# A change to a kernel

A Trainium2 kernel in raw Bass for eight cores. Each change is traced through the code before it is run; then its result is given, and at the end why.

## The inputs

From the reference program:

~~~python
D_MODEL = 1024
BATCH = 8
SEQ = 2048
DEPTH = 1
DEC_BATCH = 128
DEC_SEQ = 1
PAST_LEN = 16384
D_A = D_MODEL // 2
G_A = 4
GC_A = D_A // G_A
WINDOWS = (2, 4, 8, 16)
POOL_BUF = max(WINDOWS) - 1
D_B = D_MODEL // 2
G_B = 4
C_B = D_B // G_B
CHUNK = 128
D_IN = 2 * D_A + 3 * D_B + 2 * D_MODEL
EPS = 1e-6
def setup_inputs(seed: int = 0) -> dict:
    key = jax.random.key(seed)
    ks = jax.random.split(key, 24)
    f = jnp.float32
    nrm = lambda k, s, sc: jax.random.normal(k, s, f) * sc
    return {
        "x_prompt": nrm(ks[0], (BATCH, SEQ, D_MODEL), 1.0),
        "x_sample": nrm(ks[1], (DEC_BATCH, DEC_SEQ, D_MODEL), 1.0),
        "state_pool": nrm(ks[2], (DEPTH, DEC_BATCH, POOL_BUF, D_A), 0.6),
        "c_prompt": nrm(ks[3], (BATCH, D_MODEL), 1.0),
        "c_sample": nrm(ks[4], (DEC_BATCH, D_MODEL), 1.0),
        "w_ada": nrm(ks[5], (DEPTH, D_MODEL, 3 * D_MODEL), 0.5 * D_MODEL ** -0.5),
        "b_ada": nrm(ks[6], (DEPTH, 3 * D_MODEL), 0.02),
        "norm_gain": 1.0 + nrm(ks[7], (DEPTH, D_MODEL), 0.05),
        "w_in": nrm(ks[8], (DEPTH, D_MODEL, D_IN), D_MODEL ** -0.5),
        "pool_w": nrm(ks[9], (DEPTH, G_A, GC_A, GC_A), GC_A ** -0.5),
        "pool_b": nrm(ks[10], (DEPTH, G_A, GC_A), 0.02),
        "pool_scale": 1.0 + nrm(ks[11], (DEPTH, D_A), 0.1),
        "sgu_ln_g": 1.0 + nrm(ks[12], (DEPTH, D_B), 0.05),
        "sgu_ln_b": nrm(ks[13], (DEPTH, D_B), 0.02),
        "sgu_w": nrm(ks[14], (DEPTH, G_B, CHUNK, CHUNK), CHUNK ** -0.5),
        "sgu_b": 1.0 + nrm(ks[15], (DEPTH, G_B, CHUNK), 0.1),
        "w_branch_a": nrm(ks[16], (DEPTH, D_A, D_MODEL), D_A ** -0.5),
        "w_branch_b": nrm(ks[17], (DEPTH, D_B, D_MODEL), D_B ** -0.5),
        "w_out": nrm(ks[18], (DEPTH, D_MODEL, D_MODEL), D_MODEL ** -0.5),
        "final_gain": 1.0 + nrm(ks[19], (D_MODEL,), 0.05),
    }
~~~

## The kernel

This version passes the check below. Parts that the changes do not touch are left out, as marked.

~~~python
import numpy as np
import concourse.bass as bass
import concourse.mybir as mybir
from concourse.bass_utils import run_bass_kernel_spmd
F32, BF16 = mybir.dt.float32, mybir.dt.bfloat16
AF = mybir.ActivationFunctionType
ALU = mybir.AluOpType
D = 1024
T = 2048
NS = 16
DA = 512
DIN = 4608
PBUF = 15
EPS = 1e-6
WINDOWS = (2, 4, 8, 16)
C_A, C_GA, C_U, C_V, C_GB, C_MA, C_MB = 0, 512, 1024, 1536, 2048, 2560, 3584
NCOL = NS + T
PIECES = ((0, 414), (414, 828), (828, 1240), (1240, 1652), (1652, 2064))
PCOL = 414
SAMPLE = 16
K_SHIFT, K_SCALE, K_NG, K_PB, K_PSC, K_LNG, K_LNB, K_W00, K_INVC, K_ALL = 0, 8, 16, 24, 28, 32, 36, 40, 44, 108
NC_MOD, NC_GATE = 17, 33
SBUF_BASE = 16512
SBUF_LIMIT = 229344
O_HT = SBUF_BASE
O_XHI = O_HT + 8 * NCOL * 2
O_C = O_XHI + 8 * D * 4
O_UG = O_C + 8 * NCOL * 2
O_SGA = O_UG + 4 * NCOL * 2
O_RING = O_SGA + 4 * NCOL * 2
N_SLOT, SLOT = 7, 8192
O_CONST = O_RING + N_SLOT * SLOT
TEMP = 14464
O_TEMP = SBUF_LIMIT - TEMP
WEIGHTS = ("scale0", "scale1", "shift0", "shift1", "a", "v", "u", "gb", "ga",
           "ma0", "mb0", "bab0", "ma1", "mb1", "bab1", "gate0", "gate1", "out0", "out1")
class Count:
    def __init__(self):
        self.total, self.place = {}, {}
    def up(self, sem, key, by=1):
        self.total[sem] = self.total.get(sem, 0) + by
        self.place[sem, key] = self.total[sem]
        return by
    def at(self, sem, key):
        return self.place.get((sem, key), 1)
class Waits:
    def __init__(self, engine):
        self.engine, self.passed = engine, {}
    def wait_ge(self, sem, value):
        if self.passed.get(sem.name, 0) < value:
            self.engine.wait_ge(sem, value)
            self.passed[sem.name] = value
# ... lines 53 to 61 left out
    for half in range(2):
# ... lines 63 to 68 left out
def emit(count):
    nc = bass.Bass("TRN2", target_bir_lowering=False)
    def din(name, shape, dt=F32):
        return nc.dram_tensor(name, list(shape), dt, kind="ExternalInput").ap()
    def dout(name, shape, dt=F32):
        return nc.dram_tensor(name, list(shape), dt, kind="ExternalOutput").ap()
# ... lines 75 to 101 left out
    def sb(name, shape, dt, at):
        return nc.alloc_sbuf_tensor_at(name, list(shape), dt, offset=at)
# ... lines 104 to 108 left out
    mergedT = sb("mergedT", [128, 8, NCOL], BF16, O_C)
# ... lines 110 to 113 left out
    x_out = ([sb(f"xlo{t}", [128, D], F32, O_HT + t * 4096) for t in range(8)] + x_in[8:16]
             + [sb("xouts", [NS, D], F32, O_SGA + 8192)])
    slot_of = {}
    for n, name in enumerate(WEIGHTS):
        at_ = O_RING + (n % N_SLOT) * SLOT
# ... lines 119 to 125 left out
    def const(name, shape, dt):
        n = {F32: 4, BF16: 2}[dt]
        for d_ in shape[1:]:
            n *= d_
        here = off[0]
        off[0] += (n + 31) // 32 * 32
        assert off[0] <= O_TEMP, (name, off[0] - O_TEMP)
        return sb(name, shape, dt, here)
# ... lines 134 to 167 left out
    s_smp = sb("s_smp", [128, 4, NS], F32, O_TEMP + 1024)
    s_mid = [sb(f"s_mid{i}", [128, 4, 128], F32, O_TEMP + 2048 + i * 2048) for i in range(2)]
    W_PT = 1040
    pt = [sb(f"pt{i}", [128, W_PT], F32, O_TEMP + 6144 + i * 4160) for i in range(2)]
    sma = [sb(f"sma{i}", [128, PCOL], BF16, O_TEMP + i * 832) for i in range(3)]
    smb = [sb(f"smb{i}", [128, PCOL], BF16, O_TEMP + 2496 + i * 832) for i in range(3)]
    gate_s = sb("gate_s", [NC_GATE, D], F32, O_TEMP + 4992)
    gateB = sb("gateB", [128, D], F32, O_TEMP + 9088)
    bg = sb("bg", [NC_GATE, D], F32, O_TEMP + 9088)
    ones_g = sb("ones_g", [NC_GATE, 128], F32, O_TEMP + 13184)
    fg_bc = sb("fg_bc", [128, D], F32, O_UG)
    jk = sb("jk", [128, D], BF16, O_UG + 4096)
    gated = [sb(f"gated{i}", [128, 512], F32, O_SGA + i * 2048) for i in range(4)]
    banks = [nc.alloc_psum_tensor(f"pbk{i}", [128, 512], F32) for i in range(8)]
    S = {}
    def s(name):
        if name not in S:
            S[name] = nc.alloc_semaphore(name)
        return S[name]
    up, at = count.up, count.at
    w_ada_v = w_ada.rearrange("(k p) n -> p k n", p=128)
    w_in_v = w_in.rearrange("(k p) n -> p k n", p=128)
    w_out_v = w_out.rearrange("(k p) n -> p k n", p=128)
    w_ba_v = w_ba.rearrange("(k p) n -> p k n", p=128)
    w_bb_v = w_bb.rearrange("(k p) n -> p k n", p=128)
    w_from = {"scale0": w_ada_v[:, 0:4, D:2 * D], "scale1": w_ada_v[:, 4:8, D:2 * D],
              "shift0": w_ada_v[:, 0:4, 0:D], "shift1": w_ada_v[:, 4:8, 0:D],
              "gate0": w_ada_v[:, :, 2 * D:2 * D + 512], "gate1": w_ada_v[:, :, 2 * D + 512:3 * D],
              "out0": w_out_v[:, :, 0:512], "out1": w_out_v[:, :, 512:D]}
    for name, col in (("a", C_A), ("v", C_V), ("u", C_U), ("gb", C_GB), ("ga", C_GA), ("ma0", C_MA), ("ma1", C_MA + 512),
                      ("mb0", C_MB), ("mb1", C_MB + 512)):
        w_from[name] = w_in_v[:, :, col:col + 512]
    w_last = {"scale0": ("mod", "scale"), "scale1": ("mod", "scale"), "shift0": ("mod", "shift"), "shift1": ("mod", "shift"),
              "a": ("a", 3, 4), "v": ("v", SAMPLE), "u": ("u", 3, 4), "gb": ("gb", 3, 4), "ga": ("ga", 3, 4),
              "ma0": ("ma", 3, 4), "mb0": ("mb", 3, 4), "bab0": ("bb", 3, 4), "ma1": ("ma", 7, 4), "mb1": ("mb", 7, 4)}
    order = [("const", "first"), ("c",)]
    order += [("W", n) for n in ("scale0", "scale1", "shift0", "shift1", "a", "v")]
    for t in (0, 1, 2, 3, SAMPLE):
        order += [("X", t), ("root", t, t + 1), ("xn", t)]
    order += [("T", 0), ("T", "s"), ("mod", "scale"), ("mod", "shift"), ("E", 0), ("E", "s"), ("a", 0)]
    for b in range(4):
        if b == 3:
            order += [("a", 3), ("a", 4), ("const", "rest")]
        for i in range(4):
            t = 4 * b + i
            if b == 0:
                order += [("X", t + 4), ("root", t + 4, t + 5), ("xn", t + 4)]
                order += [("T", 1), ("E", 1)] if i == 3 else []
# ... lines 216 to 231 left out
    def next_step(wanted):
        return [steps.pop(0)] if wanted and steps else []
# ... lines 234 to 239 left out
    for g in range(4):
        for p in range(5):
            order += ([("sgu", g, p)] if g and p < 4 else []) + [("gb", g, p)] + next_step(p == 4)
        if g == 0:
            order += [("W", "mb1")]
    for g in range(4):
        for p in range(5):
            order += [("ga", g, p)] + next_step(True)
        if g == 0:
            order += [("W", "bab1")]
    assert not steps
    for half in range(2):
        for p in range(5):
            for i in range(4 * half, 4 * half + 4):
                order += [("merge", i, p)]
            if (half, p) == (0, 0):
                order += [("W", "gate0")]
            if (half, p) == (1, 0):
                order += [("W", "gate1"), ("W", "out0"), ("W", "out1")]
            if (half, p) == (1, 2):
                order += [("gate", "rows")]
            if (half, p) == (1, 3):
                order += [("gate", "spread")]
    outs = [8, 9, 10, 11, 12, 13, 14, 15, SAMPLE, 0, 1, 2, 3, 4, 5, 6, 7]
    for n, t in enumerate(outs):
        order += [("out", t)] + ([("fin", outs[n - 2])] if n > 1 else []) + ([("root2", outs[n - 1])] if n > 0 else [])
    order += [("root2", outs[-1]), ("fin", outs[-2]), ("fin", outs[-1])]
    x_order = [k[1] for k in order if k[0] == "X" and k[1] < SAMPLE]
    rows = {t: 128 for t in range(16)} | {SAMPLE: NS}
    gb_order = [k[1:] for k in order if k[0] == "gb"]
    m_order = [k[1:] for k in order if k[0] == "merge"]
    v_order = [k[1] for k in order if k[0] == "v"]
    s_order = [k[1:] for k in order if k[0] == "sgu" and k[1] != "s"]
    bank_of = {}
    def by_dve(t):
        return outs.index(t) % 2 == 1 or t == outs[-1]
    def columns(t):
        return slice(0, NS) if t == SAMPLE else slice(NS + t * 128, NS + (t + 1) * 128)
    def last_block(p):
        return (PIECES[p][1] - 1 - NS) // 512
    def x_rows(t):
        return xs if t == SAMPLE else xp[t * 128:(t + 1) * 128, :]
    def pe_program(e):
        pe = Waits(e)
        held = [None] * 8
        n_bank = [0]
        def bank(key, sem, by):
            j = n_bank[0] % 8
            n_bank[0] += 1
            if held[j]:
                pe.wait_ge(s(held[j][0]), at(*held[j]))
            held[j], bank_of[key] = (sem, by), banks[j]
            return banks[j]
        def wait_weights(name):
            if name == "v":
                pe.wait_ge(s("d_v_low"), 16)
            pe.wait_ge(s("d_" + name), at("d_" + name, 1))
        def wait_h(b):
            for q in range(b + 1):
                pe.wait_ge(s("hD"), at("hD", (q, 5)))
                pe.wait_ge(s("hA"), at("hA", (q, 7)))
        def feature_major(key, name, j, p, sem, by):
            bk, (c0, c1), w = bank(key, sem, by), PIECES[p], slot_of[name]
            wait_weights(name)
            for k in range(8):
                ins = e.matmul(bk[:, 0:c1 - c0], w[:, k, j * 128:(j + 1) * 128], hT[:, k, c0:c1], start=k == 0, stop=k == 7)
            ins.then_inc(s("bank"), up("bank", key))
        for stage, *at_ in order:
            if stage == "T" and at_[0] == "s":
                bk = bank(("T", "s"), "hS", 0)
                pe.wait_ge(s("ident_b"), at("ident_b", 0))
                pe.wait_ge(s("xn"), at("xn", SAMPLE))
                o = bk[:, :].bitcast(BF16)
                for k in range(8):
                    ins = e.transpose(o[:, k * NS:(k + 1) * NS], xn_s[:, k * 128:(k + 1) * 128], ident_b[0:NS, 0:NS])
                ins.then_inc(s("xT"), up("xT", SAMPLE))
            elif stage == "T":
                b = at_[0]
                views = []
                for q in range(4):
                    bk = bank(("T", b, q), "hD" if q < 3 else "hA", (b, (1, 3, 5, 7)[q]))
                    views.append(bk[:, :].bitcast(BF16))
                pe.wait_ge(s("ident_b"), at("ident_b", 0))
                for i in range(4):
                    t = 4 * b + i
                    pe.wait_ge(s("xn"), at("xn", t))
                    for k in range(8):
                        c0 = (k % 2) * 512 + i * 128
                        ins = e.transpose(views[k // 2][:, c0:c0 + 128], xn[x_order.index(t) % 8][:, k * 128:(k + 1) * 128], ident_b[:, :])
                    ins.then_inc(s("xT"), up("xT", t))
            elif stage == "mod":
                which = at_[0]
                bk = bank(("mod", which), "s1" if which == "scale" else "shift", 0)
                pe.wait_ge(s("silu_c"), at("silu_c", 0))
                wait_weights(which + "0")
                wait_weights(which + "1")
# ... lines 336 to 346 left out
            elif stage == "v":
                t = at_[0]
                P = rows[t]
# ... lines 350 to 377 left out
            elif stage == "sgu" and at_[0] == "s":
                bk = bank(("sgu", "s"), "s_p", 0)
                pe.wait_ge(s("vn"), at("vn", SAMPLE))
                pe.wait_ge(s("const"), at("const", "all"))
                for g in range(4):
                    ins = e.matmul(bk[:, g * NS:(g + 1) * NS], vn_s[:, g * 128:(g + 1) * 128], Dg[:, g, :], start=True, stop=True)
                ins.then_inc(s("bank"), up("bank", ("sgu", "s")))
            elif stage == "sgu":
                g, b = at_
                bk = bank(("sgu", g, b), "s_mid", (g, b))
                pe.wait_ge(s("vn"), at("vn", 4 * b + 3))
                pe.wait_ge(s("const"), at("const", "all"))
                for i in range(4):
                    ins = e.matmul(bk[:, i * 128:(i + 1) * 128], vn[:, 4 * b + i, g * 128:(g + 1) * 128], WtT[:, g, :], start=True, stop=True)
# ... lines 392 to 395 left out
            elif stage == "ga":
# ... lines 397 to 399 left out
                bk = bank(("pool_w", g, p), "ya", (g, p))
                pe.wait_ge(s("pooled"), at("pooled", (g, 0)))
                pe.wait_ge(s("pooled"), at("pooled", (g, 1)))
                e.matmul(bk[:, 0:c1 - c0], pool_w_bf[:, g, :], apool[:, g, c0:c1], start=True, stop=True).then_inc(
                    s("bank"), up("bank", ("pool_w", g, p)))
            elif stage == "merge":
# ... lines 406 to 412 left out
                bk = bank(("ba", i, p), "t1", (i, p))
                pe.wait_ge(s("ya"), at("ya", (3, p)))
                for c in range(4):
                    ins = e.matmul(bk[:, 0:c1 - c0], w[:, 0, c, j * 128:(j + 1) * 128], sga[:, c, c0:c1], start=c == 0, stop=c == 3)
                ins.then_inc(s("bank"), up("bank", ("ba", i, p)))
                bk = bank(("bb", i, p), "t2", (i, p))
                pe.wait_ge(s("yb"), at("yb", (3, p)))
                for c in range(4):
                    ins = e.matmul(bk[:, 0:c1 - c0], w[:, 1, c, j * 128:(j + 1) * 128], ug[:, c, c0:c1], start=c == 0, stop=c == 3)
                ins.then_inc(s("bank"), up("bank", ("bb", i, p)))
            elif stage == "gate" and at_[0] == "rows":
                for hh in range(2):
                    bk = bank(("gate", hh), "gate_s", hh)
                    wait_weights(f"gate{hh}")
                    for k in range(8):
                        ins = e.matmul(bk[0:NC_GATE, :], cT[:, k, :], slot_of[f"gate{hh}"][:, k, :], start=k == 0, stop=k == 7)
                    ins.then_inc(s("bank"), up("bank", ("gate", hh)))
            elif stage == "gate":
                for hh in range(2):
                    bk = bank(("gateB", hh), "gateB", hh)
                    pe.wait_ge(s("gate_s"), at("gate_s", 1))
                    pe.wait_ge(s("ones_g"), at("ones_g", 0))
                    e.matmul(bk[:, :], ones_g[32:33, :], gate_s[32:33, hh * 512:(hh + 1) * 512], start=True, stop=True).then_inc(
                        s("bank"), up("bank", ("gateB", hh)))
            elif stage == "out":
                t = at_[0]
                P = rows[t]
                pe.wait_ge(s("merged"), at("merged", (7, next(p for p in range(5) if columns(t).stop <= PIECES[p][1]))))
                for hh in range(2):
                    bk = bank(("out", t, hh), "gated", (t, hh))
                    wait_weights(f"out{hh}")
                    for k in range(8):
                        ins = e.matmul(bk[0:P, :], mergedT[:, k, columns(t)], slot_of[f"out{hh}"][:, k, :], start=k == 0, stop=k == 7)
                    ins.then_inc(s("bank"), up("bank", ("out", t, hh)))
    def act_program(e):
        act = Waits(e)
        def full(key):
            act.wait_ge(s("bank"), at("bank", key))
            return bank_of[key]
        for t in (1, 3):
            e.dma_start(out=x_in[t][:, :], in_=x_rows(t)).then_inc(s(f"d_x{t}"), up(f"d_x{t}", 0, 16))
        for stage, *at_ in order:
            if stage == "c":
                act.wait_ge(s("d_c"), 16)
                e.activation(cT[:, :, :], cT_f[:, :, :], AF.Silu).then_inc(s("silu_c"), up("silu_c", 0))
            elif stage == "X":
                t = at_[0]
                P = rows[t]
                act.wait_ge(s(f"d_x{t}"), 16)
                if t < SAMPLE:
                    n = x_order.index(t)
                    out = xn[n % 8]
                    if n > 7:
                        act.wait_ge(s("xT"), at("xT", x_order[n - 8]))
                    elif n > 3:
                        act.wait_ge(s("xn"), at("xn", 1))
                else:
                    out = xn_s
                e.activation(out[0:P, :], x_in[t][0:P, :], AF.Square, scale=D ** -0.5, accum_out=ss[0:P, t:t + 1]).then_inc(s("xx"), up("xx", t))
            elif stage == "E" and at_[0] != "s":
                b = at_[0]
                act.wait_ge(s("s1"), at("s1", 0))
                act.wait_ge(s("shift"), at("shift", 0))
                act.wait_ge(s("xT"), at("xT", 4 * b + 3))
                for k in (4, 6, 7):
                    view = bank_of["T", b, k // 2][:, :].bitcast(BF16)
# ... lines 479 to 492 left out
            elif stage == "v":
# ... lines 494 to 496 left out
                if n > 2:
                    act.wait_ge(s("vn"), at("vn", v_order[n - 3]))
                else:
                    act.wait_ge(s("hS"), at("hS", 0))
                e.activation(vg[n % 3][0:P, :], bk[0:P, :], AF.Gelu).then_inc(s("vg"), up("vg", t))
            elif stage == "u":
                g, p = at_
                c0, c1 = PIECES[p]
                bk = full(("u", g, p))
                act.wait_ge(s("const"), at("const", "all"))
                e.activation(ug[:, g, c0:c1], bk[:, 0:c1 - c0], AF.Gelu).then_inc(s("u"), up("u", (g, p)))
            elif stage == "gb":
# ... lines 509 to 512 left out
                if n > 2:
                    act.wait_ge(s("yb"), at("yb", gb_order[n - 3]))
                e.activation(sgb[n % 3][:, 0:c1 - c0], bk[:, 0:c1 - c0], AF.Silu).then_inc(s("sgb"), up("sgb", (g, p)))
            elif stage == "ga":
                g, p = at_
                c0, c1 = PIECES[p]
                bk = full(("ga", g, p))
                act.wait_ge(s("yb"), at("yb", (3, 4)))
                act.wait_ge(s("nv"), at("nv", SAMPLE))
                act.wait_ge(s("d_arows"), 32)
                e.activation(sga[:, g, c0:c1], bk[:, 0:c1 - c0], AF.Silu).then_inc(s("sga"), up("sga", (g, p)))
            elif stage == "merge":
                i, p = at_
                n, w = m_order.index((i, p)), PIECES[p][1] - PIECES[p][0]
                bk = full(("ma", i, p))
                if n > 2:
                    act.wait_ge(s("merged"), at("merged", m_order[n - 3]))
                else:
                    act.wait_ge(s("us"), at("us", (3, 3)))
                    act.wait_ge(s("us_s"), at("us_s", 0))
                e.activation(sma[n % 3][:, 0:w], bk[:, 0:w], AF.Sigmoid).then_inc(s("sma"), up("sma", (i, p)))
                bk = full(("mb", i, p))
                e.activation(smb[n % 3][:, 0:w], bk[:, 0:w], AF.Sigmoid).then_inc(s("smb"), up("smb", (i, p)))
            elif stage == "out":
                t = at_[0]
                P = rows[t]
                act.wait_ge(s("x_new"), at("x_new", (t, 0 if by_dve(t) else 1)))
                if by_dve(t):
                    act.wait_ge(s("x_dve"), at("x_dve", t))
                if t != 8:
                    act.wait_ge(s("yy"), at("yy", outs[outs.index(t) - 1]))
                e.activation(jk[0:P, :], x_out[t][0:P, :], AF.Square, scale=D ** -0.5, accum_out=ss2[0:P, t:t + 1]).then_inc(s("yy"), up("yy", t))
    def dve_program(e):
        dve = Waits(e)
        def full(key):
            dve.wait_ge(s("bank"), at("bank", key))
            return bank_of[key]
        def add(out, x, y):
            return e.scalar_tensor_tensor(out, x, 1.0, y, ALU.mult, ALU.add)
        def pool_step(g, half, i):
            w, L = WINDOWS[g], NS + half * 1024
# ... lines 554 to 556 left out
            if i <= g:
# ... lines 558 to 564 left out
                else:
                    src = pt[(i - 1) % 2]
                    new, old = src[:, c0 - base:L + 1024 - base], src[:, c0 - far - base:L + 1024 - far - base]
                add(dst[:, 0:L + 1024 - c0], new, old).then_inc(s("p_step"), up("p_step", (g, half, i)))
                return
            src = pt[g % 2]
            if half == 0:
                e.tensor_tensor(src[:, 0:16], src[:, 0:16], small[:, K_INVC + g * 16:K_INVC + (g + 1) * 16], ALU.mult).then_inc(
                    s("p_first"), up("p_first", g))
                dve.wait_ge(s("p_first"), at("p_first", g))
# ... lines 575 to 579 left out
        for stage, *at_ in order:
# ... lines 581 to 584 left out
            elif stage == "xn":
                t = at_[0]
                P = rows[t]
                dve.wait_ge(s("rr"), at("rr", t))
                out = xn_s if t == SAMPLE else xn[x_order.index(t) % 8]
                e.tensor_scalar(out[0:P, :], x_in[t][0:P, :], rr[0:P, t:t + 1], None, ALU.mult).then_inc(s("xn"), up("xn", t))
            elif stage == "mod":
                bk = full(("mod", at_[0]))
                view = bk[:, 0:8 * NC_MOD].rearrange("p (k c) -> p k c", c=NC_MOD)
                dve.wait_ge(s("d_small"), 16)
                if at_[0] == "scale":
                    e.tensor_tensor(s1[:, :, :], view, small[:, K_SCALE:K_SCALE + 8].rearrange("p (k o) -> p k o", o=1).to_broadcast(
                        [128, 8, NC_MOD]), ALU.add).then_inc(s("scale"), up("scale", 0))
                    dve.wait_ge(s("scale"), at("scale", 0))
                    e.scalar_tensor_tensor(s1[:, :, :], s1[:, :, :], 1.0, small[:, K_NG:K_NG + 8].rearrange("p (k o) -> p k o", o=1).to_broadcast(
# ... lines 600 to 658 left out
            elif stage == "tail":
                bk = full("rowsum")
                dve.wait_ge(s("d_sgb"), 16)
                for g in range(4):
                    e.scalar_tensor_tensor(Bs[:, g, :], bk[:, g * 128:(g + 1) * 128], small[:, K_LNB + g:K_LNB + g + 1], Bs[:, g, :],
                                           ALU.mult, ALU.add).then_inc(s("Bs"), up("Bs", g))
                bk = full("prefix")
                e.tensor_copy(psumT[:, :, :], bk[:, 0:4 * NS].rearrange("p (g c) -> p g c", c=NS)).then_inc(s("psum"), up("psum", 0))
                bk = full("aT")
                e.tensor_copy(a_rows[:, :], bk[0:32, :]).then_inc(s("a_rows"), up("a_rows", 0))
            elif stage == "sgu" and at_[0] == "s":
                bk = full(("sgu", "s"))
                dve.wait_ge(s("Bs"), at("Bs", 3))
                for g in range(4):
                    e.scalar_tensor_tensor(s_smp[:, g, :], bk[:, g * NS:(g + 1) * NS], small[:, K_LNG + g:K_LNG + g + 1],
                                           Bs[:, g, 0:1].to_broadcast([128, NS]), ALU.mult, ALU.add).then_inc(s("s_p"), up("s_p", 0))
                dve.wait_ge(s("s_p"), at("s_p", 0))
                dve.wait_ge(s("u"), at("u", (3, 0)))
                e.tensor_tensor(ug[:, :, 0:NS], ug[:, :, 0:NS], s_smp[:, :, :], ALU.mult).then_inc(s("us_s"), up("us_s", 0))
            elif stage == "sgu":
                g, b = at_
# ... lines 680 to 682 left out
                e.scalar_tensor_tensor(s_mid[n % 2][:, :, :], bk[:, :].rearrange("p (i t) -> p i t", t=128), small[:, K_LNG + g:K_LNG + g + 1],
                                       Bs[:, g:g + 1, :].to_broadcast([128, 4, 128]), ALU.mult, ALU.add).then_inc(
                    s("s_mid"), up("s_mid", (g, b)))
                dve.wait_ge(s("s_mid"), at("s_mid", (g, b)))
                dve.wait_ge(s("u"), at("u", (g, 4 if b == 3 else b + 1)))
                e.scalar_tensor_tensor(ug[:, g, c0:c0 + 512], ug[:, g, c0:c0 + 512], 1.0, s_mid[n % 2][:, :, :].rearrange("p i t -> p (i t)"),
                                       ALU.mult, ALU.mult).then_inc(s("us"), up("us", (g, b)))
            elif stage == "pool":
                g, half, i = at_
# ... lines 692 to 694 left out
            elif stage == "ga":
# ... lines 696 to 698 left out
                dve.wait_ge(s("sga"), at("sga", (g, p)))
                e.scalar_tensor_tensor(sga[:, g, c0:c1], bk[:, 0:c1 - c0], pb2[:, g:g + 1], sga[:, g, c0:c1], ALU.add, ALU.mult).then_inc(
                    s("ya"), up("ya", (g, p)))
            elif stage == "merge":
# ... lines 703 to 705 left out
                dve.wait_ge(s("sma"), at("sma", (i, p)))
                e.tensor_tensor(sma[n % 3][:, 0:w], bk[:, 0:w], sma[n % 3][:, 0:w], ALU.mult).then_inc(s("t1"), up("t1", (i, p)))
                bk = full(("bb", i, p))
                dve.wait_ge(s("smb"), at("smb", (i, p)))
                e.tensor_tensor(smb[n % 3][:, 0:w], bk[:, 0:w], smb[n % 3][:, 0:w], ALU.mult).then_inc(s("t2"), up("t2", (i, p)))
            elif stage == "gate" and at_[0] == "rows":
                e.memset(ones_g[:, :], 1.0).then_inc(s("ones_g"), up("ones_g", 0))
                dve.wait_ge(s("d_bg"), 16)
                for hh in range(2):
                    half = slice(hh * 512, (hh + 1) * 512)
                    bk = full(("gate", hh))
                    e.tensor_tensor(gate_s[:, half], bk[0:NC_GATE, :], bg[:, half], ALU.add).then_inc(s("gate_s"), up("gate_s", hh))
            elif stage == "gate":
                for hh in range(2):
                    bk = full(("gateB", hh))
                    e.tensor_copy(gateB[:, hh * 512:(hh + 1) * 512], bk[:, :]).then_inc(s("gateB"), up("gateB", hh))
            elif stage == "out":
                t = at_[0]
                P, n = rows[t], outs.index(t)
                dve.wait_ge(s("gateB"), at("gateB", 1))
                if t < 8 or t == SAMPLE:
                    dve.wait_ge(s(f"d_xr{t}"), 16)
                for hh in range(2):
                    half, gt = slice(hh * 512, (hh + 1) * 512), gated[(2 * n + hh) % 4]
                    bk = full(("out", t, hh))
                    if n > 1:
                        if hh == 0 or not by_dve(outs[n - 2]):
                            dve.wait_ge(s("x_new"), at("x_new", (outs[n - 2], hh)))
                        else:
                            dve.wait_ge(s("x_dve"), at("x_dve", outs[n - 2]))
                    gain = gate_s[0:P, half] if t == SAMPLE else gateB[0:P, half]
                    e.tensor_tensor(gt[0:P, :], bk[0:P, :], gain, ALU.mult).then_inc(s("gated"), up("gated", (t, hh)))
                if by_dve(t):
                    dve.wait_ge(s("gated"), at("gated", (t, 1)))
                    add(x_out[t][0:P, 512:D], x_out[t][0:P, 512:D], gt[0:P, :]).then_inc(s("x_dve"), up("x_dve", t))
            elif stage == "fin":
                t = at_[0]
                P = rows[t]
                dve.wait_ge(s("r2"), at("r2", t))
                dve.wait_ge(s("d_fg"), 16)
                e.scalar_tensor_tensor(x_out[t][0:P, :], x_out[t][0:P, :], r2[0:P, t:t + 1], fg_bc[0:P, :], ALU.mult, ALU.mult).then_inc(
                    s("y"), up("y", t))
    def pool_program(e):
        pool = Waits(e)
        def root(inv, mean, P, sem, keys):
            e.tensor_scalar(inv, mean, EPS, 1.0, ALU.add, ALU.mult).then_inc(s("eps"), up("eps", (sem, keys[-1])))
            pool.wait_ge(s("eps"), at("eps", (sem, keys[-1])))
            ins = e.tensor_tensor(inv, inv, negh[0:P, :].to_broadcast([P, len(keys)]), ALU.pow)
            ins.then_inc(s(sem), up(sem, keys[-1]))
            for key in keys[:-1]:
                count.place[sem, key] = count.place[sem, keys[-1]]
        for stage, *at_ in order:
            if stage == "W":
                name = at_[0]
                n = WEIGHTS.index(name)
                if n >= N_SLOT:
                    before = WEIGHTS[n - N_SLOT]
                    pool.wait_ge(s("bank"), at("bank", w_last[before]))
                if name.startswith("bab"):
                    c0 = 512 * int(name[3])
                    e.dma_start(out=slot_of[name][:, 0, :, :], in_=w_ba_v[:, :, c0:c0 + 512]).then_inc(s("d_" + name), up("d_" + name, 0, 16))
                    e.dma_start(out=slot_of[name][:, 1, :, :], in_=w_bb_v[:, :, c0:c0 + 512]).then_inc(s("d_" + name), up("d_" + name, 1, 16))
                elif name == "v":
                    e.dma_start(out=slot_of[name][:, 0:4, :], in_=w_from[name][:, 0:4, :]).then_inc(s("d_v_low"), up("d_v_low", 1, 16))
                    e.dma_start(out=slot_of[name][:, 4:8, :], in_=w_from[name][:, 4:8, :]).then_inc(s("d_v"), up("d_v", 1, 16))
                    e.memset(negh[:, :], -0.5).then_inc(s("negh"), up("negh", 0))
                    pool.wait_ge(s("negh"), at("negh", 0))
                else:
                    e.dma_start(out=slot_of[name][:, :, :], in_=w_from[name]).then_inc(s("d_" + name), up("d_" + name, 1, 16))
            elif stage == "root":
                t0, t1 = at_
                pool.wait_ge(s("xx"), at("xx", t1 - 1))
                root(rr[0:rows[t0], t0:t1], ss[0:rows[t0], t0:t1], rows[t0], "rr", list(range(t0, t1)))
            elif stage == "v":
                t = at_[0]
                pool.wait_ge(s("ve"), at("ve", t))
                inv = rstd[0:rows[t], t:t + 1]
                e.tensor_tensor(inv, inv, negh[0:rows[t], :], ALU.pow).then_inc(s("rstd"), up("rstd", t))
            elif stage == "gb":
                g, p = at_
                c0, c1 = PIECES[p]
                pool.wait_ge(s("sgb"), at("sgb", (g, p)))
                pool.wait_ge(s("us"), at("us", (g, last_block(p))))
                pool.wait_ge(s("us_s"), at("us_s", 0))
                e.tensor_tensor(ug[:, g, c0:c1], ug[:, g, c0:c1], sgb[gb_order.index((g, p)) % 3][:, 0:c1 - c0], ALU.mult).then_inc(
                    s("yb"), up("yb", (g, p)))
            elif stage == "merge":
                i, p = at_
                c0, c1 = PIECES[p]
                n = m_order.index((i, p)) % 3
                pool.wait_ge(s("t1"), at("t1", (i, p)))
                pool.wait_ge(s("t2"), at("t2", (i, p)))
                e.tensor_tensor(mergedT[:, i, c0:c1], sma[n][:, 0:c1 - c0], smb[n][:, 0:c1 - c0], ALU.add).then_inc(
                    s("merged"), up("merged", (i, p)))
            elif stage == "out":
                t = at_[0]
                P, n = rows[t], outs.index(t)
                for hh in range(1 if by_dve(t) else 2):
                    half = slice(hh * 512, (hh + 1) * 512)
                    pool.wait_ge(s("gated"), at("gated", (t, hh)))
                    e.tensor_tensor(x_out[t][0:P, half], x_out[t][0:P, half], gated[(2 * n + hh) % 4][0:P, :], ALU.add).then_inc(
                        s("x_new"), up("x_new", (t, hh)))
            elif stage == "root2":
                t = at_[0]
                pool.wait_ge(s("yy"), at("yy", t))
                root(r2[0:rows[t], t:t + 1], ss2[0:rows[t], t:t + 1], rows[t], "r2", [t])
    def sp_program(e):
        sp = Waits(e)
        e.dma_start(out=cT_f[:, :, :], in_=cT_l.rearrange("p (k c) -> p k c", c=NC_GATE)).then_inc(s("d_c"), up("d_c", 0, 16))
        e.dma_start(out=ident_f[:, :], in_=k_ident).then_inc(s("d_ident"), up("d_ident", 0, 16))
        for stage, *at_ in order:
            if stage == "X":
                t = at_[0]
                if t == 4:
                    sp.wait_ge(s("d_v_low"), 16)
                if t not in (1, 3):
                    e.dma_start(out=x_in[t][0:rows[t], :], in_=x_rows(t)).then_inc(s(f"d_x{t}"), up(f"d_x{t}", 0, 16))
                if t == SAMPLE:
                    e.dma_start(out=small[:, :], in_=small_l).then_inc(s("d_small"), up("d_small", 0, 16))
            elif stage == "const" and at_[0] == "load":
                sp.wait_ge(s("xn"), at("xn", 3))
                e.dma_start(out=stg_sw[:, :, :], in_=swt_l.rearrange("p (g t) -> p g t", t=128)).then_inc(s("d_sw"), up("d_sw", 0, 16))
                e.dma_start(out=stg_tril[:, :, :], in_=k_tril.rearrange("p (o t) -> p o t", o=1)).then_inc(s("d_sw"), up("d_sw", 1, 16))
                e.dma_start(out=stg_pw[:, :], in_=pw_l).then_inc(s("d_pw"), up("d_pw", 0, 16))
                e.dma_start(out=stg_psc[:, :], in_=psc_row.partition_broadcast(128)).then_inc(s("d_pw"), up("d_pw", 1, 16))
            elif stage == "const" and at_[0] == "rest":
                e.dma_start(out=Bs[:, :, :], in_=sgb_row.rearrange("o (g t) -> o g t", t=128).partition_broadcast(128)).then_inc(
                    s("d_sgb"), up("d_sgb", 0, 16))
                sp.wait_ge(s("xn"), at("xn", 7))
                spd2 = spd.rearrange("t j c -> (t j) c")
                for h in range(2):
                    e.dma_start(out=pfx[:, h, :], in_=spd2[h * 120:(h + 1) * 120, :]).then_inc(s("d_pfx"), up("d_pfx", h, 16))
                e.dma_start(out=sel_sb[:, :], in_=k_sel).then_inc(s("d_sel"), up("d_sel", 0, 16))
                e.dma_start(out=lng_bc[:, :], in_=lng_row.partition_broadcast(128)).then_inc(s("d_ln"), up("d_ln", 0, 16))
                e.dma_start(out=lnb_bc[:, :], in_=lnb_row.partition_broadcast(128)).then_inc(s("d_ln"), up("d_ln", 1, 16))
                e.dma_start(out=nps[:, 0:14, :], in_=spd[:, 1:15, :]).then_inc(s("d_nps"), up("d_nps", 0, 16))
            elif stage == "vn" and at_[0] >= 15:
                t = at_[0]
                sp.wait_ge(s("nv"), at("nv", t))
                e.dma_start(out=nvs if t == SAMPLE else nvp, in_=vg[v_order.index(t) % 3][0:rows[t], :]).then_inc(s("d_nv"), up("d_nv", t, 16))
            elif stage == "tail":
                sp.wait_ge(s("a_rows"), at("a_rows", 0))
                e.dma_start(out=nps[:, 14, :], in_=a_rows[0:NS, :]).then_inc(s("d_arows"), up("d_arows", 0, 16))
                e.dma_start(out=npp, in_=a_rows[NS:32, :]).then_inc(s("d_arows"), up("d_arows", 1, 16))
            elif stage == "merge" and at_ == [3, 1]:
                sp.wait_ge(s("bank"), at("bank", ("ma", 0, 1)))
                e.dma_start(out=bg[:, :], in_=bg_row.partition_broadcast(NC_GATE)).then_inc(s("d_bg"), up("d_bg", 0, 16))
            elif stage == "out" and at_[0] == 8:
                sp.wait_ge(s("bank"), at("bank", ("bb", 7, 4)))
                e.dma_start(out=fg_bc[:, :], in_=fg_row.partition_broadcast(128)).then_inc(s("d_fg"), up("d_fg", 0, 16))
                for t in (SAMPLE, 0, 1, 2, 3, 4, 5, 6, 7):
                    e.dma_start(out=x_out[t][0:rows[t], :], in_=x_rows(t)).then_inc(s(f"d_xr{t}"), up(f"d_xr{t}", 0, 16))
            elif stage == "fin":
                t = at_[0]
                sp.wait_ge(s("y"), at("y", t))
                out = ys if t == SAMPLE else yp[t * 128:(t + 1) * 128, :]
                e.dma_start(out=out, in_=x_out[t][0:rows[t], :]).then_inc(s(f"d_y{t}"), up(f"d_y{t}", 0, 16))
        for t in outs:
            sp.wait_ge(s(f"d_y{t}"), 16)
        sp.wait_ge(s("d_arows"), 32)
        sp.wait_ge(s("d_nps"), 16)
        sp.wait_ge(s("d_nv"), 32)
    with nc.Block() as block:
        block.tensor(pe_program)
# ... lines 870 to 874 left out
def build():
    count = Count()
    emit(count)
    count.total = {}
    return emit(count)
# ... lines 880 to 920 left out
_NC = None
def kernel(**inputs):
    global _NC
    if _NC is None:
        _NC = build()
# ... lines 926 to 936 left out
~~~

## The check

Each version is built for the chip and then run in the instruction-level simulator with its race detector on. The run must end, and the outputs must be finite and agree with the reference within bounds. A version can fail by a data race, a semaphore race, a deadlock, NaN or inf, wrong values, a read of memory that it has not written, or a refusal by the build. The simulator fills memory that was never written with NaN and refuses most reads of bytes that still belong to an earlier tile.

## Change 1, to the kernel above

~~~diff
--- before.py
+++ after.py
@@ -177,7 +177,7 @@
     ones_g = sb("ones_g", [NC_GATE, 128], F32, O_TEMP + 13184)
     fg_bc = sb("fg_bc", [128, D], F32, O_UG)
     jk = sb("jk", [128, D], BF16, O_UG + 4096)
-    gated = [sb(f"gated{i}", [128, 512], F32, O_SGA + i * 2048) for i in range(4)]
+    w_f32 = sb("w_f32", [128, 4, D], F32, O_RING + SLOT)
     banks = [nc.alloc_psum_tensor(f"pbk{i}", [128, 512], F32) for i in range(8)]
     S = {}
     def s(name):
@@ -200,6 +200,10 @@
     w_last = {"scale0": ("mod", "scale"), "scale1": ("mod", "scale"), "shift0": ("mod", "shift"), "shift1": ("mod", "shift"),
               "a": ("a", 3, 4), "v": ("v", SAMPLE), "u": ("u", 3, 4), "gb": ("gb", 3, 4), "ga": ("ga", 3, 4),
               "ma0": ("ma", 3, 4), "mb0": ("mb", 3, 4), "bab0": ("bb", 3, 4), "ma1": ("ma", 7, 4), "mb1": ("mb", 7, 4)}
+    between = {(7, 0): [("gate", "rows")], (4, 1): [("gate", "spread"), ("gated w", "load", 0)], (6, 1): [("out", "rows")],
+               (4, 2): [("gated w", 0)], (5, 2): [("gated w", 1)], (6, 2): [("gated w", 2)],
+               (7, 2): [("gated w", 3), ("gated w", "load", 1)], (6, 3): [("gated w", 4)], (7, 3): [("gated w", 5)],
+               (4, 4): [("gated w", 6)], (5, 4): [("gated w", 7)]}
     order = [("const", "first"), ("c",)]
     order += [("W", n) for n in ("scale0", "scale1", "shift0", "shift1", "a", "v")]
     for t in (0, 1, 2, 3, SAMPLE):
@@ -249,17 +253,13 @@
             order += [("W", "bab1")]
     assert not steps
     for half in range(2):
+        if half:
+            order += [("W", "gate1"), ("W", "out0"), ("W", "out1")]
         for p in range(5):
             for i in range(4 * half, 4 * half + 4):
-                order += [("merge", i, p)]
+                order += [("merge", i, p)] + between.get((i, p), [])
             if (half, p) == (0, 0):
                 order += [("W", "gate0")]
-            if (half, p) == (1, 0):
-                order += [("W", "gate1"), ("W", "out0"), ("W", "out1")]
-            if (half, p) == (1, 2):
-                order += [("gate", "rows")]
-            if (half, p) == (1, 3):
-                order += [("gate", "spread")]
     outs = [8, 9, 10, 11, 12, 13, 14, 15, SAMPLE, 0, 1, 2, 3, 4, 5, 6, 7]
     for n, t in enumerate(outs):
         order += [("out", t)] + ([("fin", outs[n - 2])] if n > 1 else []) + ([("root2", outs[n - 1])] if n > 0 else [])
@@ -271,8 +271,6 @@
     v_order = [k[1] for k in order if k[0] == "v"]
     s_order = [k[1:] for k in order if k[0] == "sgu" and k[1] != "s"]
     bank_of = {}
-    def by_dve(t):
-        return outs.index(t) % 2 == 1 or t == outs[-1]
     def columns(t):
         return slice(0, NS) if t == SAMPLE else slice(NS + t * 128, NS + (t + 1) * 128)
     def last_block(p):
@@ -434,15 +432,22 @@
                     pe.wait_ge(s("ones_g"), at("ones_g", 0))
                     e.matmul(bk[:, :], ones_g[32:33, :], gate_s[32:33, hh * 512:(hh + 1) * 512], start=True, stop=True).then_inc(
                         s("bank"), up("bank", ("gateB", hh)))
-            elif stage == "out":
-                t = at_[0]
-                P = rows[t]
+            elif stage == "out" and at_[0] == "rows":
+                for hh in range(2):
+                    bk = bank(("out", SAMPLE, hh), "gated", hh)
+                    wait_weights(f"out{hh}")
+                    pe.wait_ge(s("merged"), at("merged", (7, 0)))
+                    for k in range(8):
+                        ins = e.matmul(bk[0:NS, :], mergedT[:, k, 0:NS], slot_of[f"out{hh}"][:, k, :], start=k == 0, stop=k == 7)
+                    ins.then_inc(s("bank"), up("bank", ("out", SAMPLE, hh)))
+            elif stage == "out" and at_[0] != SAMPLE:
+                t = at_[0]
                 pe.wait_ge(s("merged"), at("merged", (7, next(p for p in range(5) if columns(t).stop <= PIECES[p][1]))))
                 for hh in range(2):
-                    bk = bank(("out", t, hh), "gated", (t, hh))
-                    wait_weights(f"out{hh}")
+                    bk = bank(("out", t, hh), "x_new", (t, hh))
+                    pe.wait_ge(s("w_gated"), at("w_gated", (7, hh)))
                     for k in range(8):
-                        ins = e.matmul(bk[0:P, :], mergedT[:, k, columns(t)], slot_of[f"out{hh}"][:, k, :], start=k == 0, stop=k == 7)
+                        ins = e.matmul(bk[:, :], mergedT[:, k, columns(t)], slot_of[f"out{hh}"][:, k, :], start=k == 0, stop=k == 7)
                     ins.then_inc(s("bank"), up("bank", ("out", t, hh)))
     def act_program(e):
         act = Waits(e)
@@ -533,12 +538,10 @@
                 e.activation(sma[n % 3][:, 0:w], bk[:, 0:w], AF.Sigmoid).then_inc(s("sma"), up("sma", (i, p)))
                 bk = full(("mb", i, p))
                 e.activation(smb[n % 3][:, 0:w], bk[:, 0:w], AF.Sigmoid).then_inc(s("smb"), up("smb", (i, p)))
-            elif stage == "out":
+            elif stage == "out" and at_[0] != "rows":
                 t = at_[0]
                 P = rows[t]
-                act.wait_ge(s("x_new"), at("x_new", (t, 0 if by_dve(t) else 1)))
-                if by_dve(t):
-                    act.wait_ge(s("x_dve"), at("x_dve", t))
+                act.wait_ge(s("x_new"), at("x_new", (t, 1)))
                 if t != 8:
                     act.wait_ge(s("yy"), at("yy", outs[outs.index(t) - 1]))
                 e.activation(jk[0:P, :], x_out[t][0:P, :], AF.Square, scale=D ** -0.5, accum_out=ss2[0:P, t:t + 1]).then_inc(s("yy"), up("yy", t))
@@ -719,25 +722,32 @@
                 for hh in range(2):
                     bk = full(("gateB", hh))
                     e.tensor_copy(gateB[:, hh * 512:(hh + 1) * 512], bk[:, :]).then_inc(s("gateB"), up("gateB", hh))
+            elif stage == "gated w" and at_[0] != "load":
+                k = at_[0]
+                dve.wait_ge(s("d_wf"), at("d_wf", k // 4))
+                dve.wait_ge(s("gateB"), at("gateB", 1))
+                dve.wait_ge(s("bank"), at("bank", ("out", SAMPLE, 1)))
+                for hh in range(2):
+                    half = slice(hh * 512, (hh + 1) * 512)
+                    e.tensor_tensor(slot_of[f"out{hh}"][:, k, :], w_f32[:, k % 4, half], gateB[:, half], ALU.mult).then_inc(
+                        s("w_gated"), up("w_gated", (k, hh)))
+            elif stage == "out" and at_[0] == "rows":
+                for hh in range(2):
+                    half = slice(hh * 512, (hh + 1) * 512)
+                    bk = full(("out", SAMPLE, hh))
+                    dve.wait_ge(s("gate_s"), at("gate_s", 1))
+                    e.tensor_tensor(gate_s[0:NS, half], bk[0:NS, :], gate_s[0:NS, half], ALU.mult).then_inc(s("gated"), up("gated", hh))
             elif stage == "out":
                 t = at_[0]
-                P, n = rows[t], outs.index(t)
-                dve.wait_ge(s("gateB"), at("gateB", 1))
                 if t < 8 or t == SAMPLE:
                     dve.wait_ge(s(f"d_xr{t}"), 16)
-                for hh in range(2):
-                    half, gt = slice(hh * 512, (hh + 1) * 512), gated[(2 * n + hh) % 4]
-                    bk = full(("out", t, hh))
-                    if n > 1:
-                        if hh == 0 or not by_dve(outs[n - 2]):
-                            dve.wait_ge(s("x_new"), at("x_new", (outs[n - 2], hh)))
-                        else:
-                            dve.wait_ge(s("x_dve"), at("x_dve", outs[n - 2]))
-                    gain = gate_s[0:P, half] if t == SAMPLE else gateB[0:P, half]
-                    e.tensor_tensor(gt[0:P, :], bk[0:P, :], gain, ALU.mult).then_inc(s("gated"), up("gated", (t, hh)))
-                if by_dve(t):
-                    dve.wait_ge(s("gated"), at("gated", (t, 1)))
-                    add(x_out[t][0:P, 512:D], x_out[t][0:P, 512:D], gt[0:P, :]).then_inc(s("x_dve"), up("x_dve", t))
+                if t == SAMPLE:
+                    add(x_out[t][:, :], x_out[t][:, :], gate_s[0:NS, :]).then_inc(s("x_new"), up("x_new", (t, 1)))
+                else:
+                    for hh in range(2):
+                        half = slice(hh * 512, (hh + 1) * 512)
+                        bk = full(("out", t, hh))
+                        e.tensor_tensor(x_out[t][:, half], bk[:, :], x_out[t][:, half], ALU.add).then_inc(s("x_new"), up("x_new", (t, hh)))
             elif stage == "fin":
                 t = at_[0]
                 P = rows[t]
@@ -797,14 +807,6 @@
                 pool.wait_ge(s("t2"), at("t2", (i, p)))
                 e.tensor_tensor(mergedT[:, i, c0:c1], sma[n][:, 0:c1 - c0], smb[n][:, 0:c1 - c0], ALU.add).then_inc(
                     s("merged"), up("merged", (i, p)))
-            elif stage == "out":
-                t = at_[0]
-                P, n = rows[t], outs.index(t)
-                for hh in range(1 if by_dve(t) else 2):
-                    half = slice(hh * 512, (hh + 1) * 512)
-                    pool.wait_ge(s("gated"), at("gated", (t, hh)))
-                    e.tensor_tensor(x_out[t][0:P, half], x_out[t][0:P, half], gated[(2 * n + hh) % 4][0:P, :], ALU.add).then_inc(
-                        s("x_new"), up("x_new", (t, hh)))
             elif stage == "root2":
                 t = at_[0]
                 pool.wait_ge(s("yy"), at("yy", t))
@@ -847,6 +849,13 @@
                 sp.wait_ge(s("a_rows"), at("a_rows", 0))
                 e.dma_start(out=nps[:, 14, :], in_=a_rows[0:NS, :]).then_inc(s("d_arows"), up("d_arows", 0, 16))
                 e.dma_start(out=npp, in_=a_rows[NS:32, :]).then_inc(s("d_arows"), up("d_arows", 1, 16))
+            elif stage == "gated w" and at_[0] == "load":
+                r = at_[1]
+                if r == 0:
+                    sp.wait_ge(s("bank"), at("bank", ("gate", 1)))
+                else:
+                    sp.wait_ge(s("w_gated"), at("w_gated", (3, 1)))
+                e.dma_start(out=w_f32[:, :, :], in_=w_out_v[:, 4 * r:4 * r + 4, :]).then_inc(s("d_wf"), up("d_wf", r, 16))
             elif stage == "merge" and at_ == [3, 1]:
                 sp.wait_ge(s("bank"), at("bank", ("ma", 0, 1)))
                 e.dma_start(out=bg[:, :], in_=bg_row.partition_broadcast(NC_GATE)).then_inc(s("d_bg"), up("d_bg", 0, 16))
~~~

### Trace

1. The hunks in order.
 - The four `gated` buffers at `O_SGA` go. `w_f32` [128, 4, 1024] F32 appears at `O_RING + SLOT`.
 - `between` places the gate stages, `("out", "rows")` and the "gated w" stages among the merges of half 1. The loads of gate1, out0 and out1 move ahead of merge (4, 0).
 - `by_dve` goes.
 - PE: the sample output becomes "rows", with banks released by `gated`. The other tiles wait on `w_gated`, with banks released by `x_new`.
 - ACT: the "out" wait is `x_new` (t, 1) only.
 - DVE: new "gated w", "out rows" and a direct add into `x_out`.
 - Pool: the "out" adds go.
 - SP: two loads of `w_f32` on `d_wf`.

2. Which ring bytes does `w_f32` cover? Its size is 4·1024·4 = 16384 bytes per partition, from `O_RING + 8192`, so it is exactly slots 1 and 2. In `WEIGHTS`, gate0 is index 15 (slot 1), gate1 16 (slot 2), out0 17 (slot 3), out1 18 (slot 4). Only gate0 and gate1 are overlaid, and no later weight uses those slots. SP waits on `at("bank", ("gate", 1))` before load 0. That increment follows both gate matmul groups, and the Trainium skill's TensorE page says matmuls complete in program order. The overwrite is ordered after the last read, and the space is already inside the ring.

3. Do the earlier weight loads overwrite live slots? gate1 evicts ma0 and waits for ("ma", 3, 4); out0 evicts mb0 and waits for ("mb", 3, 4); out1 evicts bab0 and waits for ("bb", 3, 4). All are half-0 stages. Pool issues them after merge (3, 4), which already waits on `t2` (3, 4), itself after that bank. No wait points forward in the order.

4. Do the stage names reach the right branches? `("gated w", "load", 0)` gives `at_ = ["load", 0]`: DVE skips it by `at_[0] != "load"` and SP takes it. `("gated w", 3)` makes SP test `3 == "load"`, false. `("out", "rows")` is taken before the generic branch on PE and DVE, excluded on ACT, unequal to 8 on SP, and Pool has no "out" branch now. The printed lists filter on other stage names. Names hold.

5. Gate rows now follow merge (7, 0). `bg` was requested at merge [3, 1], and DVE waits `d_bg` 16. `gate_s` lies at TEMP 4992..9088, `sma` and `smb` end at 4992, `gateB` shares 9088..13184 with `bg`. The pool steps are used up before the merges (`assert not steps`). `gateB` is written after its matmul, which waited on `gate_s` count 2, so both reads of `bg` have finished. The spread is after (4, 1), later than the rows.

6. Sample rows after merge (6, 1). PE waits for out0, out1 and `merged` (7, 0). Columns 0:16 lie in piece 0, and (7, 0) is the last piece-0 merge, so all eight features are there. DVE multiplies `bk[0:16]` by `gate_s[0:16]` in place: one PSUM operand, start partition 0 on both. It waits on `gate_s` count 2. The spread matmul reads row 32 and precedes these matmuls on PE.

7. Does "gated w" change out0 or out1 while the sample matmuls read them? DVE waits `at("bank", ("out", SAMPLE, 1))`, the second of the two groups, so both have completed. The same wait chains through `wait_weights` to the DMA that filled the slots. Stage k = 0 after (4, 2): `d_wf` ≥ 16, `gateB` ≥ 2, reads `w_f32[:, 0, half]`, writes `slot_of["out0"][:, 0, :]` and out1 likewise, `w_gated` 1 and 2. Shapes are [128, 512] throughout, F32 inputs in SBUF at partition 0, bf16 out. `w_out_v` is F32 in DRAM, so the SP load needs no cast.

8. Reload. After k = 3, `w_gated` is 8; SP waits `at("w_gated", (3, 1))` = 8 and issues load 1 with rows 4..7. Stage k = 4 uses `k % 4` = 0 and waits `d_wf` 32. The DMA page warns that two DMAs in flight on one semaphore can fill each other's count. Here the second starts only after DVE has passed 16 and finished k = 3, so 16 belongs wholly to load 0. The last, k = 7 after (5, 4), leaves `w_gated` at 16. All of rows 0..7 are written once.

9. Out tiles. PE waits `w_gated` (7, 0) = 15 for out0, and (7, 1) = 16 for out1. All increments come from DVE instructions in queue order; count 15 includes every (k, 0). DVE's queue is strict FIFO on the TensorE page's account. The bank is released by `x_new` (t, hh), incremented by the DVE add that reads it. t = 8: counts 1 and 2; t = 15: 15 and 16; SAMPLE: a single 17; t = 0: 18 and 19. PE skips SAMPLE here, so no bank is left without its reader.

10. Is the sample's `gate_s` read stale? The add for SAMPLE has no wait on `gated`, and the VectorE page warns that queue order alone does not make a same-engine read-after-write safe. Count the banks: the rows take B and B+1; merge (7, 1) takes B+2..B+5; merge (4, 2) takes B+6, B+7, B, B+1. At B and B+1 PE waits `gated` 1 and 2. DVE then waits for ("bb", 4, 2) in its own merge stage, after that PE wait. The chain DVE → PE → DVE orders the write before the later add.

11. Removed waits. ACT lost `x_dve`; both halves are now DVE's, and `x_new` (t, 1) covers (t, 0). For t < 8 and SAMPLE DVE waits `d_xr`; those loads follow ("bb", 7, 4), so hT, sga and ug are dead. With the `gated` buffers gone, nothing else writes `O_SGA` beside `xouts` in the out stages. For t = 8..15 `x_in` was loaded before `xn`, whose `rr` wait chains back to `d_x`. `fin` still waits `r2`, which comes after `yy` and so after `x_new`. The SAMPLE add takes two SBUF inputs at partition 0, [16, 1024] each.

12. Deadlock? PE at the rows needs `merged` (7, 0), which needs DVE's and ACT's merge (7, 0), earlier in the order. DVE at gated w 0 needs PE's rows stage, two merges earlier, and SP's load 0, which needs the gate rows. SP's load 1 needs gated w 3, just before it. SP reaches "out" 8 after that and needs ("bb", 7, 4), whose banks are released by earlier stages. DVE's out SAMPLE needs `d_xr16`, issued at out 8. Every wait points back in the common order.

13. Values. Folding `gateB` into the columns of w_out before rounding gives gate·(m·W) with one bf16 rounding of the weight, as before. The sample path keeps the ungated weights and its own gates. The first `emit` fills every new `place` key, so the second has true counts.

14. Partly omitted code includes pieces of `pool_step`, `sp_program` and the merge stages; nothing printed rests on a change there. The riskiest new access is the in-place gating of out0 and out1, closed by `dve.wait_ge(s("bank"), at("bank", ("out", SAMPLE, 1)))`; next is the unguarded `gate_s` read, closed by bank reuse in step 10. No fault was found, so the forecast is that it passes.

Verdict before the run: it passes the check (chance of passing: 92 in 100).

### Result

The version passed the check. It also gave the right result on a Trainium2 chip.

## Why change 1 passed

A near version failed with a data race:

~~~text
RaceCondition: Single-core race (core 0)
READ(gate_s_156) without proper synchronization with prior op WRITE(gate_s_156) which is DVE instruction #277, but this READ is only synchronized with DVE instructions through #275.
Prior Instruction I-4110 : DVE TensorTensor out=[dt.float32@gate_s_156_set:[[1024, 33], [1, 512]]] in=[dt.float32@pbk4_set:[[512, 33], [1, 512]], dt.float32@bg_158_set:[[1024, 33], [1, 512]]] op=AluOpType.add  update:S[gate_s]++1
Current Instruction I-4114 : DVE TensorTensor out=[dt.float32@gate_s_156_set:[[1024, 16], [1, 512]]] in=[dt.float32@pbk6_set:[[512, 16], [1, 512]], dt.float32@gate_s_156_set:[[1024, 16], [1, 512]]] op=AluOpType.mult  update:S[gated]++1
~~~

From that version to this one (the hunks that bear on the fault; one other is left out):

~~~diff
--- before.py
+++ after.py
@@ -201,9 +201,8 @@
               "a": ("a", 3, 4), "v": ("v", SAMPLE), "u": ("u", 3, 4), "gb": ("gb", 3, 4), "ga": ("ga", 3, 4),
               "ma0": ("ma", 3, 4), "mb0": ("mb", 3, 4), "bab0": ("bb", 3, 4), "ma1": ("ma", 7, 4), "mb1": ("mb", 7, 4)}
-    gating = {(7, 0): [("gate", "rows"), ("out", "rows")], (4, 1): [("gate", "spread"), ("gated w", "load", 0)],
-              (6, 2): [("gated w", "load", 1)]}
-    for place, ks in (((7, 1), (0,)), ((4, 2), (1,)), ((5, 2), (2,)), ((6, 2), (3,)), ((6, 3), (4,)), ((7, 3), (5,)), ((4, 4), (6,)),
-                      ((5, 4), (7,))):
-        gating[place] = [("gated w", k) for k in ks] + gating.get(place, [])
+    between = {(7, 0): [("gate", "rows")], (4, 1): [("gate", "spread"), ("gated w", "load", 0)], (6, 1): [("out", "rows")],
+               (4, 2): [("gated w", 0)], (5, 2): [("gated w", 1)], (6, 2): [("gated w", 2)],
+               (7, 2): [("gated w", 3), ("gated w", "load", 1)], (6, 3): [("gated w", 4)], (7, 3): [("gated w", 5)],
+               (4, 4): [("gated w", 6)], (5, 4): [("gated w", 7)]}
     order = [("const", "first"), ("c",)]
     order += [("W", n) for n in ("scale0", "scale1", "shift0", "shift1", "a", "v")]
@@ -737,4 +736,5 @@
                     half = slice(hh * 512, (hh + 1) * 512)
                     bk = full(("out", SAMPLE, hh))
+                    dve.wait_ge(s("gate_s"), at("gate_s", 1))
                     e.tensor_tensor(gate_s[0:NS, half], bk[0:NS, :], gate_s[0:NS, half], ALU.mult).then_inc(s("gated"), up("gated", hh))
             elif stage == "out":
~~~

In the `("out", "rows")` stage the Vector engine multiplies the bank by `gate_s[0:NS, half]`, which the same engine wrote in the gate rows stage. The near version broke here. The line that guards the read directly is `dve.wait_ge(s("gate_s"), at("gate_s", 1))`, a wait for both halves.

The near version lacked that line and ran the sample rows directly after the gate rows, at `(7, 0)`. Its message names the pair: the add that writes `gate_s` from `pbk4` (I-4110, instruction #277) and the multiply that reads `gate_s` with `pbk6` (I-4114), synchronized only through #275. The wait on the sample's bank proves nothing about `gate_s`.

Here the move to `(6, 1)` gives a second order. The spread at `(4, 1)` comes first: PE waits for `gate_s`, and DVE waits for the `gateB` bank. By the code this alone would order the read; the wait without the move, and the move without the wait, are not run.

The message applies a rule that the VectorE page states: program order and DRAIN do not make a same-engine read-after-write safe. On a chip the near version is not run.

The trace in hindsight. The forecast was right. Step 6 decided the pair that raced: it records the DVE wait on `gate_s` count 2 before the in-place multiply. Step 10 closes the later read: banks B and B+1 return as the last two of merge `(4, 2)`, PE waits for `gated` 1 and 2 there, and DVE then waits for the bank of `("bb", 4, 2)`. The recount agrees for the ring slots, `w_gated` 8, 15 and 16, `d_wf` 16 and 32, and `x_new` 17 for SAMPLE. One remark is false: step 14 counts `sp_program` among the partly omitted code, but it is printed whole; the forecast does not rest on that. Step 14 also ranked the gating of out0 and out1 as riskiest, while the near version broke at the read of step 6. The pass settles the doubt on the `gate_s` add in the simulator, and the chip's right result is a separate run.

To carry over. When a change makes a Vector instruction read what an earlier Vector instruction wrote, look for a wait on the writer's semaphore, or a chain through another engine that returns to a Vector wait before the read. A wait on the other operand's bank is not enough by itself: the engine that fills the bank may not have waited for that write.
